# A change to a kernel

A Trainium2 kernel in Tile. Each change is traced through the code before it is run; then its result is given, and at the end why.

## The inputs

From the reference program:

~~~python
D_MODEL = 1024
BATCH = 1
SEQ = 1024
DEPTH = 1
N_GROUPS = 4
GROUP_W = D_MODEL // N_GROUPS
MIX_W = N_GROUPS * GROUP_W
HEADS = 4
HEAD_DIM = GROUP_W // HEADS
Q_BLOCK = 128
EPS = 1e-6
NSA_KV_DIM = HEAD_DIM
CMP_LEN = 32
CMP_STRIDE = 16
CMP_HIDDEN = 256
SLC_BLOCK = 64
SLC_TOPK = 16
WINDOW = 512
N_NSA_BRANCH = 3
DIFF_QK_DIM = HEAD_DIM // 2
DIFF_V_DIM = HEAD_DIM
RET_CHUNK = 128
SSM_HEAD_DIM = HEAD_DIM
SSM_HEADS = GROUP_W // SSM_HEAD_DIM
SSM_GROUPS = 2
SSM_STATE = 128
CONV_W = 4
CONV_CH = GROUP_W + 2 * SSM_GROUPS * SSM_STATE
SSM_CHUNK = 128
N_ALIBI_HEADS = 2 * HEADS
IN_W = sum(w for _, w in IN_LAYOUT)
kernel_name = "hymba_nsa_diff_retnet_ssd_trunk"
_first_inputs = setup_inputs
_narrow_inputs = setup_inputs
~~~

The reference program's inputs, by name, type and shape:

~~~text
x: float32 [1, 1024, 1024]
norm_w: float32 [1, 1024]
w_in: float32 [1, 1024, 3984]
w_out: float32 [1, 1024, 1024]
nsa_pe_k: float32 [1, 32, 64]
nsa_pe_v: float32 [1, 32, 64]
nsa_w_ck1: float32 [1, 2048, 256]
nsa_w_ck2: float32 [1, 256, 64]
nsa_w_cv1: float32 [1, 2048, 256]
nsa_w_cv2: float32 [1, 256, 64]
diff_lam_q1: float32 [1, 32]
diff_lam_k1: float32 [1, 32]
diff_lam_q2: float32 [1, 32]
diff_lam_k2: float32 [1, 32]
diff_subln_w: float32 [1, 64]
ret_gn_w: float32 [1, 256]
ssm_conv_w: float32 [1, 4, 768]
ssm_conv_b: float32 [1, 768]
ssm_dt_bias: float32 [1, 4]
ssm_A_log: float32 [1, 4]
ssm_D: float32 [1, 4]
ssm_norm_w: float32 [1, 256]
final_norm_w: float32 [1024]
~~~

## The kernel

This version passes the check below. Parts that the changes do not touch are left out, as marked.

~~~python
import math
from contextlib import ExitStack
import numpy as np
import concourse.bass as bass
import concourse.tile as tile
from concourse import mybir
from concourse._compat import with_exitstack
F32 = mybir.dt.float32
F32R = mybir.dt.float32r
BF16 = mybir.dt.bfloat16
AF = mybir.ActivationFunctionType
ALU = mybir.AluOpType
AX = mybir.AxisListType.X
PSUM = bass.MemoryType.PSUM
S = 1024
D = 1024
P = 128
NT = S // P
# ... lines 19 to 25 left out
OFF = {}
# ... lines 27 to 31 left out
    OFF[_n] = _o
    _o += _w
def shape_constants():
# ... lines 35 to 52 left out
    ret = np.concatenate([dec.reshape(P, -1), xi.reshape(P, -1), zeta, cd], axis=1)
# ... lines 54 to 65 left out
def merge(*streams):
    live = [[g, float(n), 0] for g, n in streams]
    while live:
        s = min(live, key=lambda e: e[2] / e[1])
        try:
            next(s[0])
            s[2] += 1
        except StopIteration:
            live.remove(s)
def run(g):
    for _ in g:
        pass
def chain(*gens):
    for g in gens:
        yield from g
@with_exitstack
def hybrid_trunk_kernel(ctx: ExitStack, tc: tile.TileContext, a, out, dbg=None):
    nc = tc.nc
    V, A, T, G, SP = nc.vector, nc.scalar, nc.tensor, nc.gpsimd, nc.sync
# ... lines 85 to 95 stand in the diff
    def sb(tag, shape, dt=F32):
        uid[0] += 1
        name = f"{tag}{uid[0]}"
        if tag in rings:
            return rings[tag].tile(shape, dt, name=name, padded_shape=[P] + list(shape[1:]))
        assert slots[tag], tag + " has no free slot"
        s = slots[tag].pop(0)
        t = s.tile(shape, dt, name=name)
        held[t.tensor.name] = (tag, s)
        return t
    def free(*tiles):
        for t in tiles:
            tag, s = held.pop(t.tensor.name)
# ... lines 109 to 115 stand in the diff
    def bc(ap, n):
        return ap[:, :, None].to_broadcast([ap.shape[0], ap.shape[1], n])
    tri = const("tri", [P, 3, P])
    SP.dma_start(tri, a["c_tri"].rearrange("p (a b) -> p a b", a=3))
    ident, tri_le, tri_gt = tri[:, 0, :], tri[:, 1, :], tri[:, 2, :]
# ... lines 121 to 124 left out
    for n, cnt in NVEC:
        vofs[n] = r
        src = a[n][0]
        if len(src.shape) == 1:
            src = src.rearrange("(r c) -> r c", c=P)
        elif src.shape[1] == 64:
            src = src.rearrange("(r two) c -> r (two c)", two=2)
        else:
            src = src.rearrange("w (r c) -> (w r) c", c=P)
# ... lines 134 to 143 left out
        xx = sb("P", [P, D])
# ... lines 145 to 148 left out
    pv = ps("mm", [P, P])
# ... lines 150 to 156 left out
    def rsqrt_mean(dst, ssq, n):
        V.tensor_scalar(dst, ssq, 1.0 / n, EPS, op0=ALU.mult, op1=ALU.add)
        G.tensor_tensor(dst, dst, mhalf[:, :dst.shape[-1]], op=ALU.pow)
    h_hi = [sb("h", [P, S], F32R) for _ in range(NK)]
    h_lo = [sb("h", [P, S], F32R) for _ in range(NK)]
    for u in range(2):
        for t in range(4 * u, 4 * u + 4):
            if u:
# ... lines 165 to 171 stand in the diff
            rsqrt_mean(ss[:, 1:2], ss[:, 0:1], D)
            V.tensor_scalar(xt[t], xt[t], ss[:, 1:2], None, op0=ALU.mult)
        for k in range(NK):
            pt = ps("PT", [P, 512])
            for q in range(4):
                T.transpose(pt[:, q * P:(q + 1) * P], xt[4 * u + q][:, k * P:(k + 1) * P], ident)
            hs = slice(u * 512, u * 512 + 512)
            A.activation(h_hi[k][:, hs], pt, AF.Copy, scale=vcol("norm_w", k))
# ... lines 180 to 186 stand in the diff
    m_causal, m_lower, m_causal_t = mk[:, 0:P], mk[:, P:2 * P], mk[:, 2 * P:3 * P]
    m_cmp = mk[:, 3 * P:].rearrange("p (i n) -> p i n", n=64)
    ident_bf = const("ident_bf", [P, P], BF16)
    V.tensor_copy(ident_bf, ident)
    ones = const("ones", [P, P])
    G.memset(ones, 1.0)
    cret = const("cret", [P, 512 + 256 + 4 + 2])
    SP.dma_start(cret, a["c_ret"])
# ... lines 195 to 197 left out
    def weights(w, cols):
        c = sum(n for _, n in cols)
        step = 8 if c <= 128 else 4
        parts = []
        for k0 in range(0, NK, step):
            raw = sb("wraw", [P, step, c])
            o = 0
            for off, n in cols:
                SP.dma_start(raw[:, :, o:o + n], w[:, k0:k0 + step, off:off + n])
# ... lines 207 to 213 stand in the diff
    def proj_t(cols, evac):
        w = weights(w_in, cols)
        for u in range(2):
            hs = slice(u * 512, u * 512 + 512)
            p = ps("mm", [P, 512])
            for k in range(NK):
                T.matmul(p, w[k][0], h_hi[k][:, hs], start=(k == 0), stop=False)
                T.matmul(p, w[k][1], h_hi[k][:, hs], start=False, stop=False)
                T.matmul(p, w[k][0], h_lo[k][:, hs], start=False, stop=(k == NK - 1))
                if k == 3:
                    yield
            evac(u, p)
            yield
    def proj_n(cols, evac):
        c = sum(n for _, n in cols)
        w = weights(w_in, cols)
        for t in range(NT):
            hs = slice(t * P, (t + 1) * P)
            p = ps("mm", [P, c])
            for k in range(NK):
                T.matmul(p, h_hi[k][:, hs], w[k][0], start=(k == 0), stop=False)
                T.matmul(p, h_hi[k][:, hs], w[k][1], start=False, stop=False)
                T.matmul(p, h_lo[k][:, hs], w[k][0], start=False, stop=(k == NK - 1))
            evac(t, p)
            yield
    def split(hi, lo, src, scale=1.0):
        A.activation(hi, src, AF.Copy, scale=scale)
        if scale == 1.0:
            V.tensor_tensor(lo, src, hi.bitcast(F32), op=ALU.subtract)
        else:
# ... lines 244 to 255 stand in the diff
    for i, n in enumerate(("diff_lam_q1", "diff_lam_k1", "diff_lam_q2", "diff_lam_k2")):
        SP.dma_start(lamt[:, i, :], a[n].to_broadcast([P, 32]))
    lam = const("lam", [P, 4])
    V.tensor_tensor(lamt[:, 0:3:2, :], lamt[:, 0:3:2, :], lamt[:, 1:4:2, :], op=ALU.mult)
    V.tensor_reduce(lam[:, 0:2], lamt[:, 0:3:2, :], axis=AX, op=ALU.add)
    A.activation(lam[:, 0:2], lam[:, 0:2], AF.Exp)
# ... lines 262 to 291 stand in the diff
            yield c0, e
            c0 = e
    def softmax_rows(s, n, nm, den, pt):
        V.tensor_reduce(nm, s[:, :n], axis=AX, op=ALU.max, negate=True)
        A.activation(pt[:, :n], s[:, :n], AF.Exp, bias=nm, scale=1.0, accum_out=den)
    def transposed_pv(o, blocks, first, last):
        done = 0
        i = 0
        while i < len(blocks):
            grp, cols = [], 0
# ... lines 302 to 306 left out
            pt = ps("PT", [P, 512])
# ... lines 308 to 310 left out
            hi, lo = sb("pth", [P, 512], F32R), sb("ptl", [P, 512], F32R)
            split(hi[:kk, :cols], lo[:kk, :cols], pt[:kk, :cols])
            for (vv, pb), c in grp:
                w = len(pb) * P
                oc = slice(pb[0][0], pb[0][0] + w)
                done += 1
                T.matmul(o[:, oc], vv, hi[:kk, c:c + w], start=(first and done == 1), stop=False)
                T.matmul(o[:, oc], vv, lo[:kk, c:c + w], start=False, stop=(last and done == len(blocks)))
            yield
    r0 = const("r0", [P, NT, 4])
# ... lines 321 to 329 stand in the diff
                n = (i + 1) * P
# ... lines 331 to 337 stand in the diff
                    T.matmul(s[:, i * P:n], ident_bf, m_causal, start=False, stop=True)
                    pp = sb("P", [P, S])
                    softmax_rows(s, n, st[:, m:m + 1], st[:, 2 + m:3 + m], pp)
                    pm.append(pp)
                V.tensor_scalar(st[:, 2:4], st[:, 2:4], 1e-30, None, op0=ALU.max)
                V.reciprocal(st[:, 4:6], st[:, 2:4])
                V.tensor_copy(r0[:, i, h:h + 1], st[:, 4:5])
                V.scalar_tensor_tensor(st[:, 6:7], st[:, 5:6], neglam, st[:, 2:3], op0=ALU.mult, op1=ALU.mult)
                V.scalar_tensor_tensor(pm[0][:, :n], pm[1][:, :n], st[:, 6:7], pm[0][:, :n],
                                       op0=ALU.mult, op1=ALU.add)
                pa.append(pm[0])
                yield
            o = ps("O", [P, 256])
# ... lines 351 to 364 stand in the diff
    def diff_finish():
        for t in range(NT):
            p = ps("PT", [P, 256])
            for j in range(2):
                T.transpose(p[:, j * P:(j + 1) * P], y_diff[j][:, t * P:(t + 1) * P], ident)
            y, sq, st = sb("t", [P, 4, 64]), sb("t", [P, 4, 64]), sb("sm", [P, 8])
            V.tensor_tensor(y, p.rearrange("p (h d) -> p h d", h=4), bc(r0[:, t, :], 64), op=ALU.mult)
            G.tensor_tensor(sq, y, y, op=ALU.mult)
            V.tensor_reduce(st[:, 0:4], sq, axis=AX, op=ALU.add)
            rsqrt_mean(st[:, 4:8], st[:, 0:4], 64)
            V.tensor_tensor(y, y, bc(st[:, 4:8], 64), op=ALU.mult)
            SP.dma_start(d_diff[t * P:(t + 1) * P, :].rearrange("p (h d) -> p h d", h=4), y)
            yield
        free(y_diff[0], y_diff[1])
    dtt = const("dtt", [P, 10, 32])
    ex = const("ex", [P, 3, 32])
    hst = const("hst", [P, 2, P])
    dskip = const("dskip", [P, 4])
    cwh = const("cwh", [P, 30])
    def ssd_prep():
        b = const("ssmb", [P, 8])
        SP.dma_start(b[:, 0:4], a["ssm_dt_bias"].to_broadcast([P, 4]))
        SP.dma_start(b[:, 4:8], a["ssm_A_log"].to_broadcast([P, 4]))
        SP.dma_start(dskip, a["ssm_D"].to_broadcast([P, 4]))
        V.tensor_scalar(cwh, vec[:, vofs["ssm_conv_w"]:vofs["ssm_conv_w"] + 30], 0.5, None, op0=ALU.mult)
        A.activation(b[:, 4:8], b[:, 4:8], AF.Exp)
        V.tensor_scalar(b[:, 4:8], b[:, 4:8], -1.0, None, op0=ALU.mult)
        u, w, e, r, s, s2, acc, dt, da, dd = [dtt[:, i, :] for i in range(10)]
        def hb(ap):
            return ap[:, None, :].to_broadcast([P, NT, 4])
        def v3(ap):
            return ap.rearrange("p (c h) -> p c h", h=4)
        V.tensor_tensor(v3(u), dtraw, hb(b[:, 0:4]), op=ALU.add)
        V.scalar_tensor_tensor(w, u, -1.0, u, op0=ALU.mult, op1=ALU.max)
        A.activation(e, w, AF.Exp, scale=-1.0)
        V.tensor_scalar(w, e, 2.0, None, op0=ALU.add)
        V.reciprocal(r, w)
        V.tensor_tensor(s, e, r, op=ALU.mult)
        V.tensor_tensor(s2, s, s, op=ALU.mult)
        V.tensor_scalar(acc, s2, 1.0 / 17, None, op0=ALU.mult)
        for d in (15, 13, 11, 9, 7, 5, 3):
            V.scalar_tensor_tensor(acc, acc, 1.0 / d, s2, op0=ALU.add, op1=ALU.mult)
        V.scalar_tensor_tensor(acc, acc, 1.0, s, op0=ALU.add, op1=ALU.mult)
        V.tensor_scalar(w, u, 0.0, None, op0=ALU.max)
        V.scalar_tensor_tensor(dt, acc, 2.0, w, op0=ALU.mult, op1=ALU.add)
        V.tensor_tensor(v3(da), v3(dt), hb(b[:, 4:8]), op=ALU.mult)
        p = ps("PT", [P, 96])
        T.matmul(p[:, 0:32], tri_le, da, start=True, stop=True)
        T.matmul(p[:, 32:64], tri_gt, da, start=True, stop=True)
        T.matmul(p[:, 64:96], ones, da, start=True, stop=True)
        A.activation(ex, p.rearrange("p (a c) -> p a c", a=3), AF.Exp)
# ... lines 416 to 454 stand in the diff
            xs = sb("t", [P, 2, 2, 64])
            V.tensor_tensor(xs[:, 0], xn, bc(dt[:, hc], 64), op=ALU.mult)
            G.tensor_tensor(xs[:, 1], xn, bc(dd[:, hc], 64), op=ALU.mult)
            tr = sb("t", [P, 2, P])
            for h in range(2):
                V.tensor_scalar(tr[:, h, :], tri_le, da[:, c * 4 + 2 * g + h:c * 4 + 2 * g + h + 1], None,
                                op0=ALU.mult)
            p2 = ps("PT", [P, 2, P])
            T.matmul(p2, tri_gt, tr, start=True, stop=False)
            T.matmul(p2, ident_bf, m_causal_t[:, None, :].to_broadcast([P, 2, P]), start=False, stop=True)
            seg = sb("t", [P, 2, P])
# ... lines 466 to 472 stand in the diff
            hv = hst[:, g, :].rearrange("p (h d) -> p h d", h=2)
            V.tensor_tensor(hv, hv, bc(ex[:, 2, hc], 64), op=ALU.mult)
            V.tensor_tensor(hst[:, g, :], hst[:, g, :], p3[:, 256:384], op=ALU.add)
            y = sb("t", [P, 2, 2, 64])
            V.tensor_tensor(y[:, 0], p3[:, 128:256].rearrange("p (h d) -> p h d", h=2), bc(ex[:, 0, hc], 64),
                            op=ALU.mult)
            G.tensor_tensor(y[:, 1], xn, bc(dskip[:, 2 * g:2 * g + 2], 64), op=ALU.mult)
            G.tensor_tensor(y[:, 0], y[:, 0], y[:, 1], op=ALU.add)
# ... lines 481 to 505 stand in the diff
            T.transpose(p1[:, 1, :], k, ident)
            for h in range(2):
                hs = slice(64 * h, 64 * h + 64)
                pw = p1[:, 0, :] if h == 0 else ps("PT", [P, P])
                T.matmul(pw, k[hs, :], q[hs, :], start=True, stop=True)
# ... lines 511 to 517 left out
            p2 = ps("PT", [P, 2, P])
# ... lines 519 to 523 left out
            for h in range(2):
                hs = slice(64 * h, 64 * h + 64)
# ... lines 526 to 528 left out
            st = sb("sm", [P, 8])
            pv = p2[:, 0, :].rearrange("p (h d) -> p h d", h=2)
            V.tensor_reduce(st[:, 0:2], pv, axis=AX, op=ALU.add)
            V.tensor_scalar(st[:, 0:2], st[:, 0:2], 1.0 / 64, None, op0=ALU.mult)
            V.tensor_tensor(o[:, 0], pv, bc(st[:, 0:2], 64), op=ALU.subtract)
            G.tensor_tensor(o[:, 1], o[:, 0], o[:, 0], op=ALU.mult)
            V.tensor_reduce(st[:, 2:4], o[:, 1], axis=AX, op=ALU.add)
            rsqrt_mean(st[:, 4:6], st[:, 2:4], 64)
# ... lines 537 to 559 stand in the diff
        for t in range(4):
            kb = 4 * u + t
            pt = ps("PT", [P, P])
# ... lines 563 to 585 stand in the diff
        A.activation(ev, p, AF.Copy)
# ... lines 587 to 593 stand in the diff
                SP.dma_start(kvs[n][64:128, 0:511], src[:, 1:512])
            else:
                SP.dma_start(kvs[n][64:128, 511:1023], src)
    k1c = const("k1c", [P, 64], F32R)
# ... lines 598 to 611 stand in the diff
                    s = src[:, :, 2 * jj:2 * jj + 1]
                else:
                    s = kvs[n][:, 16:1024].rearrange("p (n l) -> p n l", l=16)[:, :, 2 * jj - 16:2 * jj - 15]
                G.tensor_scalar(blk[:, jj, 0:63], s.rearrange("p n l -> p (n l)"),
# ... lines 616 to 630 stand in the diff
                V.tensor_tensor(hid[:, half, :], p, th[:, 0, :], op=ALU.mult)
                yield
            free(blk)
            p = ps("mm", [P, 64])
            if n == "k":
                for half in range(2):
                    T.matmul(p[0:64, :], w2[:, half, :], hid[:, half, :], start=(half == 0), stop=(half == 1))
# ... lines 638 to 640 left out
            else:
                for half in range(2):
                    T.matmul(p[0:64, :], hid[:, half, :], w2[:, half, :], start=(half == 0), stop=(half == 1))
                split(vvc[:, 0:64], vvc[:, 64:128], p[0:64, :])
            yield
    y_nsa = {}
    def gate_prep():
        A.activation(gates, gates, AF.Tanh, scale=0.5)
# ... lines 649 to 661 stand in the diff
                T.matmul(s[:, n, :], q2[h][:, qs], k2c, start=False, stop=(n == 1))
            V.tensor_reduce(st[:, 0:2], s, axis=AX, op=ALU.max, negate=True)
            V.tensor_scalar(st[:, 0:2], st[:, 0:2], 1e30, None, op0=ALU.min)
            pc = sb("t", [P, 2, 64])
            for n in range(2):
                A.activation(pc[:, n, :], s[:, n, :], AF.Exp, bias=st[:, n:n + 1], scale=1.0,
# ... lines 668 to 670 left out
            V.tensor_tensor(st[:, 4:6], st[:, 4:6], gates[:, i, 6 * hp:6 * hp + 6:3], op=ALU.mult)
            V.tensor_tensor(pc, pc, bc(st[:, 4:6], 64), op=ALU.mult)
            yield from transposed_pv(o, [(vvc, [(n * P, pc[:, n, :]) for n in range(2)])], True, False)
            for bi, b in enumerate(("win", "slc")):
                b0 = max(0, i - 4) if b == "win" else 0
                n = (i + 1 - b0) * P
# ... lines 677 to 683 stand in the diff
                        diag = c1 == n
                        T.matmul(s[:, c0:c1], q1[h][:, qs], k1[b][:, kc], start=True, stop=False)
                        T.matmul(s[:, c0:c1], q2[h][:, qs], k2[b][:, kc], start=False, stop=not (lower or diag))
# ... lines 687 to 690 left out
                    pt = sb("P", [P, S])
                    softmax_rows(s, n, st[:, m:m + 1], st[:, 2 + m:3 + m], pt)
                    pp.append(pt)
                V.tensor_scalar(st[:, 2:4], st[:, 2:4], 1e-30, None, op0=ALU.max)
                V.reciprocal(st[:, 4:6], st[:, 2:4])
# ... lines 696 to 702 stand in the diff
                yield from transposed_pv(o, blocks, False, b == "slc")
            tmp = sb("t", [P, P])
            for m in range(2):
                hs = slice(m * 64, m * 64 + 64)
                A.activation(tmp[hs, :], o[64:128, m * P:(m + 1) * P], AF.Copy)
                V.tensor_tensor(y_nsa[hp][hs, qs], o[0:64, m * P:(m + 1) * P], tmp[hs, :], op=ALU.add)
            yield
        for h in (2 * hp, 2 * hp + 1):
            free(q1[h], q2[h])
        if hp == 1:
# ... lines 713 to 725 stand in the diff
        th = sb("t", [P, 256])
        A.activation(th, p, AF.Tanh, scale=0.5)
        V.scalar_tensor_tensor(th, th, 1.0, p, op0=ALU.add, op1=ALU.mult)
        SP.dma_start(d_zs[t * P:(t + 1) * P, :], th)
    mix_hi, mix_lo = {}, {}
    def mix_tiles(ct):
# ... lines 732 to 738 stand in the diff
        mix_tiles(hp)
        for u in range(2):
# ... lines 741 to 747 stand in the diff
        wv = const("wv%d" % base, [P, 2])
        for j in range(2):
            s, f = scal(j)
# ... lines 751 to 760 stand in the diff
                for t in range(4):
                    A.activation(zr[:, t, :], yr[:, t, :], AF.Square, accum_out=st[:, t:t + 1])
                rsqrt_mean(st[:, 4:8], st[:, 0:4], 256)
                V.tensor_tensor(yr, yr, bc(st[:, 4:8], 256), op=ALU.mult)
                free(zr)
            for j in range(2):
                p = ps("PT", [P, 512])
                for t in range(4):
                    T.transpose(p[:, t * P:(t + 1) * P], yr[:, t, j * P:(j + 1) * P], ident)
                if base == 6:
                    A.activation(mix_hi[6 + j][:, us], p, AF.Copy, scale=wv[:, j:j + 1])
                    V.scalar_tensor_tensor(mix_lo[6 + j][:, us], p, wv[:, j:j + 1],
                                           mix_hi[6 + j][:, us].bitcast(F32), op0=ALU.mult, op1=ALU.subtract)
                else:
# ... lines 775 to 786 stand in the diff
        for c in range(4):
            w = weights(w_out, [(c * 256, 256)])
            cs = slice(c * 256, c * 256 + 256)
            for t in range(NT):
                hs = slice(t * P, (t + 1) * P)
                p = ps("mm" if t % 2 else "O", [P, 256])
# ... lines 793 to 798 left out
                A.activation(junk, res[t][:, cs], AF.Square, accum_out=sq[t][:, c:c + 1])
                if c == 3:
                    V.tensor_reduce(sq[t][:, 4:5], sq[t][:, 0:4], axis=AX, op=ALU.add)
                    rsqrt_mean(sq[t][:, 5:6], sq[t][:, 4:5], D)
                    V.scalar_tensor_tensor(res[t], res[t], sq[t][:, 5:6], fw, op0=ALU.mult, op1=ALU.mult)
                    SP.dma_start(out[0, hs, :], res[t])
# ... lines 805 to 842 stand in the diff
    run(mix_rows(2, d_diff, lambda j: (vcol("subln", 0), 0.5 * (1.0 - LAM_INIT))))
    for hp in range(2):
        run(mix_nsa(hp))
    run(out_proj())
# ... lines 847 to 849 left out
def kernel(**inputs):
    import concourse.bacc as bacc
    from concourse.bass_utils import run_bass_kernel_spmd
# ... lines 853 to 855 left out
    given.update(shape_constants())
    for n, v in given.items():
# ... lines 858 to 864 stand in the diff
~~~

## The check

Each version is built for the chip and then run in the instruction-level simulator with its race detector on. The run must end, and the outputs must be finite and agree with the reference within bounds. A version can fail by a data race, a semaphore race, a deadlock, NaN or inf, wrong values, a read of memory that it has not written, or a refusal by the build. The simulator fills memory that was never written with NaN and refuses most reads of bytes that still belong to an earlier tile. Tile gives a tile its slot at its first write; tiles of one tag take their slots in the order in which the code first writes them, while other ready work may be reordered; a deadlock over slots is found when the kernel is built.

## Change 1, to the kernel above

~~~diff
--- before.py
+++ after.py
@@ -85,11 +85,11 @@
     pool = ctx.enter_context(tc.tile_pool(name="sb", bufs=1))
     psum = ctx.enter_context(tc.tile_pool(name="ps", bufs=1, space=PSUM))
     dram = ctx.enter_context(tc.tile_pool(name="dr", bufs=1, space=bass.MemoryType.DRAM))
-    RINGS = dict(wraw=(1, 4352), whi=(2, 4352), wlo=(2, 4352), ev=(3, 2048), P=(5, 4096), pth=(2, 2048),
-                 ptl=(2, 2048), t=(6, 1024), sm=(32, 32))
-    SLOTS = dict(h=16, stk=8, vv=4, m=5)
+    RINGS = dict(wraw=(1, 4352), whi=(2, 4352), wlo=(2, 4352), ev=(4, 2048), P=(6, 4096), pth=(2, 2048),
+                 ptl=(2, 2048), t=(6, 1024), sm=(32, 32), cin=(2, 2080), ch=(3, 1536))
+    SLOTS = dict(h=16, b=13)
     rings = {n: pool.ring(b * sz, name="r_" + n) for n, (b, sz) in RINGS.items()}
-    slots = {n: [pool.ring(4128 if n == "m" else 4096, name=f"s_{n}{i}") for i in range(c)]
+    slots = {n: [pool.ring(4096, name=f"s_{n}{i}") for i in range(c)]
              for n, c in SLOTS.items()}
     held = {}
     uid = [0]
@@ -109,7 +109,7 @@
             slots[tag].append(s)
     def const(name, shape, dt=F32):
         return pool.tile(shape, dt, name=name, tag=name, bufs=1)
-    PSB = dict(S=2, PT=2, O=1, mm=1)
+    PSB = dict(S1=1, S2=1, PT=2, O=1, mm=2)
     def ps(tag, shape):
         uid[0] += 1
         return psum.tile(shape, F32, name=f"{tag}{uid[0]}", tag=tag, bufs=PSB[tag])
@@ -165,7 +165,7 @@
                 xx = sb("P", [P, D])
                 SP.dma_start(xx, x[t * P:(t + 1) * P, :])
                 xt.append(xx)
-            sq = sb("m", [P, D])
+            sq = sb("b", [P, D])
             ss = sb("sm", [P, 2])
             A.activation(sq, xt[t], AF.Square, accum_out=ss[:, 0:1])
             free(sq)
@@ -180,7 +180,7 @@
             V.scalar_tensor_tensor(h_lo[k][:, hs], pt, vcol("norm_w", k), h_hi[k][:, hs].bitcast(F32),
                                    op0=ALU.mult, op1=ALU.subtract)
     mk = const("mk", [P, 3 * P + NT * 64], BF16)
-    mkf = sb("m", [P, 3 * P + NT * 64])
+    mkf = sb("b", [P, 3 * P + NT * 64])
     SP.dma_start(mkf, a["c_masks"])
     G.tensor_scalar(mk, mkf, 1.0, 0.0, op0=ALU.mult, op1=ALU.add)
     free(mkf)
@@ -207,7 +207,7 @@
                 o += n
             hi = sb("whi", [P, step, c], F32R)
             lo = sb("wlo", [P, step, c], F32R)
-            G.tensor_scalar(hi, raw, 1.0, 0.0, op0=ALU.mult, op1=ALU.add)
+            A.activation(hi, raw, AF.Copy)
             G.tensor_tensor(lo, raw, hi.bitcast(F32), op=ALU.subtract)
             parts.append((hi, lo))
         return [(parts[k // step][0][:, k % step, :], parts[k // step][1][:, k % step, :]) for k in range(NK)]
@@ -244,12 +244,14 @@
             V.scalar_tensor_tensor(lo, src, scale, hi.bitcast(F32), op0=ALU.mult, op1=ALU.subtract)
     def move(dst, src):
         SP.dma_start(dst.bitcast(F32), src.bitcast(F32))
-    vvd = [sb("vv", [P, NT, P], F32R) for _ in range(4)]
     gates = const("gates", [P, NT, 12])
     dtraw = const("dtraw", [P, NT, 4])
+    d_vd = dram.tile([P, 4, NT, P], F32R, name="d_vd")
     def evac_n1(t, p):
-        for h in range(4):
-            split(vvd[h][:, t, 0:64], vvd[h][:, t, 64:128], p[:, h * 64:h * 64 + 64])
+        st = sb("ev", [P, 4, P], F32R)
+        pv = p[:, 0:256].rearrange("p (h d) -> p h d", h=4)
+        split(st[:, :, 0:64], st[:, :, 64:128], pv)
+        move(d_vd[:, :, t, :], st)
         V.tensor_copy(gates[:, t, :], p[:, 256:268])
         V.tensor_copy(dtraw[:, t, :], p[:, 268:272])
     lamt = sb("t", [P, 4, 32])
@@ -262,30 +264,35 @@
     V.tensor_tensor(lam[:, 2:3], lam[:, 1:2], lam[:, 0:1], op=ALU.subtract)
     V.tensor_scalar(lam[:, 2:3], lam[:, 2:3], -LAM_INIT, None, op0=ALU.add)
     neglam = lam[:, 2:3]
-    qa, ka = {}, {}
-    def evac_diff(kind, j):
-        store = qa if kind == "q" else ka
-        scale = 32.0 ** -0.5 if kind == "q" else 1.0
+    d_kaug = dram.tile([64, S], F32R, name="d_kaug")
+    d_qaug = dram.tile([8, 64, S], F32R, name="d_qaug")
+    G.dma_start(d_kaug, a["c_kaug"])
+    G.dma_start(d_qaug, a["c_qaug"])
+    qa, ka, vd = {}, {}, {}
+    def stack_store(name, n):
+        return dram.tile([2, n, S], F32R, name=name)
+    d_dq, d_dk, d_nq = (stack_store("d_" + n, 256) for n in ("dq", "dk", "nq"))
+    d_nk = stack_store("d_nk", P)
+    def evac_split(store, j, scale=1.0):
         def f(u, p):
             hi, lo = sb("ev", [P, 512], F32R), sb("ev", [P, 512], F32R)
             split(hi, lo, p, scale)
-            us = slice(u * 512, u * 512 + 512)
-            for m in range(4):
-                h = 2 * j + m // 2
-                if u == 0:
-                    d = sb("stk", [P, S], F32R)
-                    store[h, m % 2] = d
-                    G.dma_start(d[96:128, :], a["c_qaug"][4 + h, 0:32, :] if kind == "q" else a["c_kaug"][0:32, :])
-                d = store[h, m % 2]
-                ms = slice(32 * m, 32 * m + 32)
-                move(d[0:32, us], hi[ms, :])
-                if kind == "q":
-                    move(d[32:64, us], hi[ms, :])
-                    move(d[64:96, us], lo[ms, :])
-                else:
-                    move(d[32:64, us], lo[ms, :])
-                    move(d[64:96, us], hi[ms, :])
+            for i, e in enumerate((hi, lo)):
+                move(store[i, j * P:(j + 1) * P, u * 512:u * 512 + 512], e)
         return f
+    def load_diff(h):
+        vd[h] = sb("b", [P, NT, P], F32R)
+        move(vd[h], d_vd[:, h])
+        for m in range(2):
+            rs = slice(64 * h + 32 * m, 64 * h + 32 * m + 32)
+            q, k = sb("b", [P, S], F32R), sb("b", [P, S], F32R)
+            qa[h, m], ka[h, m] = q, k
+            for i, (a_, b_) in enumerate(((0, 0), (0, 1), (1, 0))):
+                ds_ = slice(32 * i, 32 * i + 32)
+                move(k[ds_, :], d_dk[b_, rs, :])
+                move(q[ds_, :], d_dq[a_, rs, :])
+            move(q[96:128, :], d_qaug[4 + h, 0:32, :])
+            move(k[96:128, :], d_kaug[0:32, :])
     def score_chunks(c0, c1):
         while c0 < c1:
             e = min(c1, (c0 // 512 + 1) * 512)
@@ -321,9 +328,14 @@
     y_diff = {}
     def diff_head(h):
         j, h2 = divmod(h, 2)
+        if h == 0:
+            load_diff(0)
         if h2 == 0:
-            y_diff[j] = sb("m", [P, S])
+            y_diff[j] = sb("b", [P, S])
         for ip in range(4):
+            if ip == 2 and h < 3:
+                need("diff1" if h else "diff0")
+                load_diff(h + 1)
             pair = (2 * ip, 2 * ip + 1)
             pa = []
             for i in pair:
@@ -331,7 +343,7 @@
                 st = sb("sm", [P, 8])
                 pm = []
                 for m in range(2):
-                    s = ps("S", [P, S])
+                    s = ps("S1", [P, 512]) if n <= 512 else ps("S2", [P, S])
                     for c0, c1 in score_chunks(0, n):
                         T.matmul(s[:, c0:c1], qa[h, m][:, i * P:(i + 1) * P], ka[h, m][:, c0:c1],
                                  start=True, stop=(c1 < n))
@@ -351,14 +363,14 @@
             blocks = []
             for kb in range(pair[1] + 1):
                 pb = [(n * P, pa[n][:, kb * P:(kb + 1) * P]) for n in range(2) if kb <= pair[n]]
-                blocks.append((vvd[h][:, kb, :], pb))
+                blocks.append((vd[h][:, kb, :], pb))
             yield from transposed_pv(o, blocks, True, True)
             tmp = sb("t", [P, 256])
             hs = slice(h2 * 64, h2 * 64 + 64)
             A.activation(tmp[hs, :], o[64:128, :], AF.Copy)
             V.tensor_tensor(y_diff[j][hs, ip * 256:(ip + 1) * 256], o[0:64, :], tmp[hs, :], op=ALU.add)
             yield
-        free(qa[h, 0], qa[h, 1], ka[h, 0], ka[h, 1], vvd[h])
+        free(qa[h, 0], qa[h, 1], ka[h, 0], ka[h, 1], vd[h])
     d_diff = dram.tile([S, 256], F32, name="d_diff")
     d_ret = dram.tile([S, 256], F32, name="d_ret")
     d_ssm = dram.tile([S, 256], F32, name="d_ssm")
@@ -416,39 +428,39 @@
         V.tensor_tensor(dd, dt, ex[:, 1, :], op=ALU.mult)
         V.memset(hst, 0.0)
         yield
-    conv_out = {}
+    d_conv = dram.tile([6, P, S], F32, name="d_conv")
     def evac_conv(i):
         st = {}
         def f(u, p):
+            cin = sb("cin", [P, 516])
             if u == 0:
-                st["cin"] = sb("m", [P, 4 + S])
-                conv_out[i] = sb("m", [P, S])
-                V.memset(st["cin"][:, 0:4], 0.0)
-            cin, o = st["cin"], conv_out[i]
-            b = u * 512
-            A.activation(cin[:, 4 + b:4 + b + 512], p, AF.Copy)
-            acc = o[:, b:b + 512]
-            A.activation(acc, cin[:, 4 + b:4 + b + 512], AF.Identity, bias=cwh[:, 24 + i:25 + i],
-                         scale=cwh[:, 18 + i:19 + i])
+                V.memset(cin[:, 0:4], 0.0)
+            else:
+                V.tensor_copy(cin[:, 0:4], st["cin"][:, 512:516])
+            st["cin"] = cin
+            A.activation(cin[:, 4:516], p, AF.Copy)
+            acc = sb("ev", [P, 512])
+            A.activation(acc, cin[:, 4:516], AF.Identity, bias=cwh[:, 24 + i:25 + i], scale=cwh[:, 18 + i:19 + i])
             for w in range(3):
-                V.scalar_tensor_tensor(acc, cin[:, 1 + w + b:1 + w + b + 512], cwh[:, 6 * w + i:6 * w + i + 1],
+                V.scalar_tensor_tensor(acc, cin[:, 1 + w:513 + w], cwh[:, 6 * w + i:6 * w + i + 1],
                                        acc, op0=ALU.mult, op1=ALU.add)
             th = sb("ev", [P, 512])
             A.activation(th, acc, AF.Tanh)
             V.scalar_tensor_tensor(acc, th, 1.0, acc, op0=ALU.add, op1=ALU.mult)
-            if u == 1:
-                free(cin)
+            SP.dma_start(d_conv[i, :, u * 512:u * 512 + 512], acc)
         return f
     def ssd_group(g):
-        xT, bT, cT = conv_out[g], conv_out[2 + g], conv_out[4 + g]
         dt, da, dd = dtt[:, 7, :], dtt[:, 8, :], dtt[:, 9, :]
         for c in range(NT):
             cs = slice(c * P, (c + 1) * P)
             hc = slice(c * 4 + 2 * g, c * 4 + 2 * g + 2)
+            ch = sb("ch", [P, 3, P])
+            SP.dma_start(ch, d_conv[g:6:2, :, cs].rearrange("a p c -> p a c"))
+            xT, bT, cT = ch[:, 0, :], ch[:, 1, :], ch[:, 2, :]
             p1 = ps("PT", [P, 384])
-            T.transpose(p1[:, 0:128], xT[:, cs], ident)
-            T.transpose(p1[:, 128:256], bT[:, cs], ident)
-            T.matmul(p1[:, 256:384], bT[:, cs], cT[:, cs], start=True, stop=True)
+            T.transpose(p1[:, 0:128], xT, ident)
+            T.transpose(p1[:, 128:256], bT, ident)
+            T.matmul(p1[:, 256:384], bT, cT, start=True, stop=True)
             xb = sb("t", [P, 2, P])
             A.activation(xb, p1[:, 0:256].rearrange("p (a c) -> p a c", a=2), AF.Copy)
             xn = xb[:, 0, :].rearrange("p (h d) -> p h d", h=2)
@@ -466,7 +478,7 @@
             A.activation(seg, p2, AF.Exp)
             V.tensor_tensor(seg, p1[:, None, 256:384].to_broadcast([P, 2, P]), seg, op=ALU.mult)
             p3 = ps("PT", [P, 384])
-            T.matmul(p3[:, 128:256], cT[:, cs], hst[:, g, :], start=True, stop=True)
+            T.matmul(p3[:, 128:256], cT, hst[:, g, :], start=True, stop=True)
             T.matmul(p3[:, 256:384], xb[:, 1, :], xs[:, 1], start=True, stop=True)
             for h in range(2):
                 T.matmul(p3[:, h * 64:h * 64 + 64], seg[:, h, :], xs[:, 0, h, :], start=True, stop=True)
@@ -481,25 +493,27 @@
             V.tensor_tensor(y[:, 0], p3[:, 0:128].rearrange("p (h d) -> p h d", h=2), y[:, 0], op=ALU.add)
             SP.dma_start(d_ssm[cs, g * P:(g + 1) * P].rearrange("p (h d) -> p h d", h=2), y[:, 0])
             yield
-        free(xT, bT, cT)
-    rq, rk, rv = {}, {}, {}
-    def evac_copy(store, j):
+    d_rqk = dram.tile([2, 2, P, S], F32, name="d_rqk")
+    d_rv = dram.tile([S, 256], F32, name="d_rv")
+    def evac_rqk(i, j):
         def f(u, p):
-            if u == 0:
-                store[j] = sb("m", [P, S])
-            A.activation(store[j][:, u * 512:u * 512 + 512], p, AF.Copy)
+            e = sb("ev", [P, 512])
+            A.activation(e, p, AF.Copy)
+            SP.dma_start(d_rqk[i, j, :, u * 512:u * 512 + 512], e)
         return f
     def evac_rv(t, p):
-        if t % 4 == 0:
-            rv[t // 4] = sb("m", [P, 4, 256])
-        A.activation(rv[t // 4][:, t % 4, :], p, AF.Copy)
+        e = sb("ev", [P, 256])
+        A.activation(e, p, AF.Copy)
+        SP.dma_start(d_rv[t * P:(t + 1) * P, :], e)
     sbd = const("sbd", [P, P])
     def ret_pair(j):
         V.memset(sbd, 0.0)
         for c in range(NT):
             cs = slice(c * P, (c + 1) * P)
-            q, k = rq[j][:, cs], rk[j][:, cs]
-            v = rv[c // 4][:, c % 4, j * P:(j + 1) * P]
+            ch = sb("ch", [P, 3, P])
+            SP.dma_start(ch[:, 0:2, :], d_rqk[:, j, :, cs].rearrange("a p c -> p a c"))
+            SP.dma_start(ch[:, 2, :], d_rv[cs, j * P:(j + 1) * P])
+            q, k, v = ch[:, 0, :], ch[:, 1, :], ch[:, 2, :]
             v3 = v.rearrange("p (h d) -> p h d", h=2)
             w = sb("t", [P, 2, P])
             p1 = ps("PT", [P, 2, P])
@@ -537,23 +551,15 @@
             V.tensor_tensor(o[:, 0], o[:, 0], bc(st[:, 4:6], 64), op=ALU.mult)
             SP.dma_start(d_ret[cs, j * P:(j + 1) * P].rearrange("p (h d) -> p h d", h=2), o[:, 0])
             yield
-        free(rq[j], rk[j])
-        if j == 1:
-            free(rv[0], rv[1])
     q1, q2, k1, k2 = {}, {}, {}, {}
     vvs = {}
-    def evac_nsa_k(u, p):
-        hi, lo = sb("ev", [P, 512], F32R), sb("ev", [P, 512], F32R)
-        split(hi, lo, p)
-        us = slice(u * 512, u * 512 + 512)
-        for b, n in enumerate(("slc", "win")):
-            if u == 0:
-                k1[n], k2[n] = sb("vv", [P, S], F32R), sb("vv", [P, S], F32R)
-                G.dma_start(k2[n][64:128, :], a["c_kaug"])
-            bs = slice(64 * b, 64 * b + 64)
-            move(k1[n][0:64, us], hi[bs, :])
-            move(k1[n][64:128, us], lo[bs, :])
-            move(k2[n][0:64, us], hi[bs, :])
+    def load_nsa_k(n):
+        bs = slice(64, 128) if n == "win" else slice(0, 64)
+        k1[n], k2[n] = sb("b", [P, S], F32R), sb("b", [P, S], F32R)
+        move(k1[n][0:64, :], d_nk[0, bs, :])
+        move(k1[n][64:128, :], d_nk[1, bs, :])
+        move(k2[n][0:64, :], d_nk[0, bs, :])
+        move(k2[n][64:128, :], d_kaug)
     def evac_nsa_v(u, p):
         vt = sb("ev", [P, 512])
         A.activation(vt, p, AF.Copy)
@@ -563,23 +569,15 @@
             T.transpose(pt, vt[:, t * P:(t + 1) * P], ident)
             for b, n in enumerate(("slc", "win")):
                 if kb == 0:
-                    vvs[n] = sb("m", [P, NT, P], F32R)
+                    vvs[n] = sb("b", [P, NT, P], F32R)
                 split(vvs[n][:, kb, 0:64], vvs[n][:, kb, 64:128], pt[:, b * 64:b * 64 + 64])
-    def evac_nsa_q(j):
-        def f(u, p):
-            hi, lo = sb("ev", [P, 512], F32R), sb("ev", [P, 512], F32R)
-            split(hi, lo, p, 0.125)
-            us = slice(u * 512, u * 512 + 512)
-            for h2 in range(2):
-                h = 2 * j + h2
-                if u == 0:
-                    q1[h], q2[h] = sb("stk", [P, S], F32R), sb("stk", [P, S], F32R)
-                    G.dma_start(q2[h][64:128, :], a["c_qaug"][h])
-                hs = slice(64 * h2, 64 * h2 + 64)
-                move(q1[h][0:64, us], hi[hs, :])
-                move(q1[h][64:128, us], hi[hs, :])
-                move(q2[h][0:64, us], lo[hs, :])
-        return f
+    def load_nsa_q(h):
+        q1[h], q2[h] = sb("b", [P, S], F32R), sb("b", [P, S], F32R)
+        hs = slice(64 * h, 64 * h + 64)
+        move(q1[h][0:64, :], d_nq[0, hs, :])
+        move(q1[h][64:128, :], d_nq[0, hs, :])
+        move(q2[h][0:64, :], d_nq[1, hs, :])
+        move(q2[h][64:128, :], d_qaug[h])
     kvs = {}
     def evac_cmp(u, p):
         ev = sb("ev", [P, 512])
@@ -587,7 +585,7 @@
         b = u * 512
         for i, n in enumerate("kv"):
             if u == 0:
-                kvs[n] = sb("m", [P, S])
+                kvs[n] = sb("b", [P, S])
             src = ev[64 * i:64 * i + 64, :]
             SP.dma_start(kvs[n][0:64, b:b + 512], src)
             if u == 0:
@@ -598,14 +596,14 @@
     k2c = const("k2c", [P, 64], F32R)
     vvc = const("vvc", [64, P], F32R)
     def compress():
+        w2, hid = const("cw2", [P, 2, 64]), const("chid", [P, 2, 64])
         G.dma_start(k2c[64:128, :], a["c_kaugc"])
         for n in "kv":
-            blk = sb("m", [P, 16, 64])
+            blk = sb("b", [P, 16, 64])
             V.memset(blk[:, :, 63:64], 0.0)
             src = kvs[n][:, 0:1008].rearrange("p (n l) -> p n l", l=16)
             pe = vofs["nsa_pe_" + n]
             w1 = a["nsa_w_c%s1" % n][0].rearrange("(j p) c -> p j c", p=P)
-            w2 = sb("t", [P, 2, 64])
             SP.dma_start(w2, a["nsa_w_c%s2" % n][0].rearrange("(j p) c -> p j c", p=P))
             for jj in range(16):
                 if jj < 8:
@@ -616,15 +614,15 @@
                                 vec[:, pe + jj:pe + jj + 1], None, op0=ALU.add)
             free(kvs[n])
             yield
-            hid = sb("t", [P, 2, 64])
             for half in range(2):
                 p = ps("mm", [P, 64])
-                for q in range(4):
-                    wt = sb("whi" if q % 2 else "wlo", [P, 4, P])
-                    SP.dma_start(wt, w1[:, 4 * q:4 * q + 4, half * P:(half + 1) * P])
-                    for jj in range(4):
-                        T.matmul(p, wt[:, jj, :], blk[:, 4 * q + jj, :], start=(q + jj == 0),
-                                 stop=(q == 3 and jj == 3))
+                for q in range(2):
+                    wt = sb("b", [P, 8, P])
+                    SP.dma_start(wt, w1[:, 8 * q:8 * q + 8, half * P:(half + 1) * P])
+                    for jj in range(8):
+                        T.matmul(p, wt[:, jj, :], blk[:, 8 * q + jj, :], start=(q + jj == 0),
+                                 stop=(q == 1 and jj == 7))
+                    free(wt)
                 th = sb("t", [P, 2, 64])
                 A.activation(th[:, 0, :], p, AF.Tanh, scale=0.5)
                 V.tensor_scalar(th[:, 0, :], th[:, 0, :], 0.5, 0.5, op0=ALU.mult, op1=ALU.add)
@@ -649,13 +647,13 @@
         V.tensor_scalar(gates, gates, 0.5, 0.5, op0=ALU.mult, op1=ALU.add)
         yield
     def nsa_pair(hp):
-        y_nsa[hp] = sb("m", [P, S])
+        y_nsa[hp] = sb("b", [P, S])
         for i in range(NT):
             qs = slice(i * P, (i + 1) * P)
             heads = (2 * hp, 2 * hp + 1)
             o = ps("O", [P, 256])
             st = sb("sm", [P, 8])
-            s = ps("S", [P, 2, 64])
+            s = ps("S1", [P, 2, 64])
             T.matmul(s, ident_bf, m_cmp[:, i:i + 1, :].to_broadcast([P, 2, 64]), start=True, stop=False)
             for n, h in enumerate(heads):
                 T.matmul(s[:, n, :], q1[h][:, qs], k1c, start=False, stop=False)
@@ -677,7 +675,7 @@
                 st = sb("sm", [P, 8])
                 pp = []
                 for m, h in enumerate(heads):
-                    s = ps("S", [P, S])
+                    s = ps("S1", [P, 512]) if n <= 512 else ps("S2", [P, S])
                     for c0, c1 in score_chunks(0, n):
                         kc = slice(b0 * P + c0, b0 * P + c1)
                         lower = b == "win" and i >= 4 and c0 == 0
@@ -696,7 +694,7 @@
                 gi = 6 * hp + (2 if b == "win" else 1)
                 V.tensor_tensor(st[:, 4:6], st[:, 4:6], gates[:, i, gi:gi + 4:3], op=ALU.mult)
                 for m in range(2):
-                    G.tensor_scalar(pp[m][:, :n], pp[m][:, :n], st[:, 4 + m:5 + m], None, op0=ALU.mult)
+                    (G if m else V).tensor_scalar(pp[m][:, :n], pp[m][:, :n], st[:, 4 + m:5 + m], None, op0=ALU.mult)
                 yield
                 blocks = [(vvs[b][:, b0 + kb, :], [(m * P, pp[m][:, kb * P:(kb + 1) * P]) for m in range(2)])
                           for kb in range(n // P)]
@@ -713,13 +711,13 @@
             for b in ("win", "slc"):
                 free(k1[b], k2[b], vvs[b])
     z = {}
+    d_z = dram.tile([6, P, S], F32, name="d_z")
     def evac_z(ct):
         def f(u, p):
-            if u == 0:
-                z[ct] = sb("stk", [P, S])
             th = sb("ev", [P, 512])
             A.activation(th, p, AF.Tanh, scale=0.5)
-            V.scalar_tensor_tensor(z[ct][:, u * 512:u * 512 + 512], th, 1.0, p, op0=ALU.add, op1=ALU.mult)
+            V.scalar_tensor_tensor(th, th, 1.0, p, op0=ALU.add, op1=ALU.mult)
+            SP.dma_start(d_z[ct, :, u * 512:u * 512 + 512], th)
         return f
     d_zs = dram.tile([S, 256], F32, name="d_zs")
     def evac_zs(t, p):
@@ -732,7 +730,8 @@
         mix_hi[ct], mix_lo[ct] = sb("h", [P, S], F32R), sb("h", [P, S], F32R)
     def gated_split(ct, us, src, scal):
         pr = sb("ev", [P, 512])
-        V.scalar_tensor_tensor(pr, src, scal, z[ct][:, us], op0=ALU.mult, op1=ALU.mult)
+        SP.dma_start(pr, d_z[ct, :, us])
+        V.scalar_tensor_tensor(pr, src, scal, pr, op0=ALU.mult, op1=ALU.mult)
         A.activation(mix_hi[ct][:, us], pr, AF.Copy)
         G.tensor_tensor(mix_lo[ct][:, us], pr, mix_hi[ct][:, us].bitcast(F32), op=ALU.subtract)
     def mix_nsa(hp):
@@ -741,7 +740,7 @@
             us = slice(u * 512, u * 512 + 512)
             gated_split(hp, us, y_nsa[hp][:, us], 0.5)
             yield
-        free(y_nsa[hp], z[hp])
+        free(y_nsa[hp])
     def mix_rows(base, src, scal):
         for j in range(2):
             mix_tiles(base + j)
@@ -751,10 +750,10 @@
             V.tensor_scalar(wv[:, j:j + 1], s, f, None, op0=ALU.mult)
         for u in range(2):
             us = slice(u * 512, u * 512 + 512)
-            yr = sb("m", [P, 4, 256])
+            yr = sb("b", [P, 4, 256])
             SP.dma_start(yr, src[us, :].rearrange("(t p) c -> p t c", p=P))
             if base == 6:
-                zr = sb("m", [P, 4, 256])
+                zr = sb("b", [P, 4, 256])
                 SP.dma_start(zr, d_zs[us, :].rearrange("(t p) c -> p t c", p=P))
                 V.scalar_tensor_tensor(yr, yr, 0.5, zr, op0=ALU.mult, op1=ALU.mult)
                 st = sb("sm", [P, 8])
@@ -775,12 +774,10 @@
                     gated_split(base + j, us, p, wv[:, j:j + 1])
                 yield
             free(yr)
-        if base != 6:
-            free(z[base], z[base + 1])
     def out_proj():
-        fw = sb("m", [P, D])
+        fw = sb("b", [P, D])
         SP.dma_start(fw, a["final_norm_w"][None, :].to_broadcast([P, D]))
-        res = [sb("P" if t < 5 else "vv", [P, D]) for t in range(NT)]
+        res = [sb("P" if t < 5 else "b", [P, D]) for t in range(NT)]
         for t in range(NT):
             SP.dma_start(res[t], x[t * P:(t + 1) * P, :])
         sq = [const("osq%d" % t, [P, 8]) for t in range(NT)]
@@ -805,38 +802,72 @@
                 yield
     def cols(name, i=0):
         return [(OFF[name] + i * P, P)]
+    def pt(name, j, evac):
+        return proj_t(cols(name, j), evac)
     run(proj_n([(OFF["diff_v"], 256), (OFF["gate"], 12), (OFF["dt"], 4)], evac_n1))
-    run(proj_t(cols("diff_q"), evac_diff("q", 0)))
-    run(proj_t(cols("diff_k"), evac_diff("k", 0)))
-    def ssm_stream():
-        yield from ssd_prep()
-        for g in range(2):
-            for i in (g, 2 + g, 4 + g):
-                yield from proj_t(cols("xbc", i), evac_conv(i))
-            yield from ssd_group(g)
-    run(chain(diff_head(0), diff_head(1)))
-    run(ssm_stream())
-    run(proj_t(cols("diff_q", 1), evac_diff("q", 1)))
-    run(proj_t(cols("diff_k", 1), evac_diff("k", 1)))
-    run(chain(diff_head(2), diff_head(3)))
-    run(diff_finish())
-    run(proj_n([(OFF["ret_v"], 256)], evac_rv))
-    for j in range(2):
-        run(proj_t(cols("ret_q", j), evac_copy(rq, j)))
-        run(proj_t(cols("ret_k", j), evac_copy(rk, j)))
-        run(ret_pair(j))
-    run(proj_n([(OFF["ssm_z"], 256)], evac_zs))
-    run(proj_t([(OFF["k_cmp"], 128)], evac_cmp))
-    run(compress())
-    run(proj_t([(OFF["k_slc"], 64), (OFF["k_win"], 64)], evac_nsa_k))
-    run(proj_t([(OFF["v_slc"], 64), (OFF["v_win"], 64)], evac_nsa_v))
-    run(gate_prep())
-    for j in range(2):
-        run(proj_t(cols("nsa_q", j), evac_nsa_q(j)))
-        run(nsa_pair(j))
-    for ct, n in ((2, "diff_z"), (4, "ret_z"), (0, "nsa_z")):
+    run(pt("diff_q", 0, evac_split(d_dq, 0, 32.0 ** -0.5)))
+    run(pt("diff_k", 0, evac_split(d_dk, 0)))
+    conv = {i: pt("xbc", i, evac_conv(i)) for i in range(6)}
+    done = set()
+    def projections():
+        yield from conv[0]
+        yield from conv[2]
+        yield from conv[4]
+        done.add("conv0")
+        run(ssd_prep())
+        run(gate_prep())
+        yield from pt("diff_q", 1, evac_split(d_dq, 1, 32.0 ** -0.5))
+        yield from pt("diff_k", 1, evac_split(d_dk, 1))
+        done.add("diff1")
+        yield from conv[1]
+        yield from conv[3]
+        yield from conv[5]
+        done.add("conv1")
+        yield from proj_n([(OFF["ret_v"], 256)], evac_rv)
         for j in range(2):
-            run(proj_t(cols(n, j), evac_z(ct + j)))
+            yield from pt("ret_q", j, evac_rqk(0, j))
+            yield from pt("ret_k", j, evac_rqk(1, j))
+        done.add("ret")
+        yield from proj_t([(OFF["k_cmp"], 128)], evac_cmp)
+        done.add("cmp")
+        yield from proj_t([(OFF["k_slc"], 64), (OFF["k_win"], 64)], evac_split(d_nk, 0))
+        yield from pt("nsa_q", 0, evac_split(d_nq, 0, 0.125))
+        yield from proj_t([(OFF["v_slc"], 64), (OFF["v_win"], 64)], evac_nsa_v)
+        yield from pt("nsa_q", 1, evac_split(d_nq, 1, 0.125))
+        done.add("nsa")
+        yield from proj_n([(OFF["ssm_z"], 256)], evac_zs)
+        for ct, n in ((4, "ret_z"), (2, "diff_z"), (0, "nsa_z")):
+            for j in range(2):
+                yield from pt(n, j, evac_z(ct + j))
+    proj = projections()
+    done.add("diff0")
+    def need(what):
+        while what not in done:
+            next(proj)
+    def consumers():
+        for h in range(4):
+            if h == 2:
+                need("conv0")
+                yield from ssd_group(0)
+            yield from diff_head(h)
+        need("conv1")
+        yield from ssd_group(1)
+        need("ret")
+        yield from ret_pair(0)
+        yield from ret_pair(1)
+        need("cmp")
+        yield from compress()
+        yield from diff_finish()
+        need("nsa")
+        for n in ("win", "slc"):
+            load_nsa_k(n)
+        load_nsa_q(0)
+        load_nsa_q(1)
+        yield from nsa_pair(0)
+    merge((consumers(), 200), (proj, 108))
+    load_nsa_q(2)
+    load_nsa_q(3)
+    run(nsa_pair(1))
     free(*h_hi, *h_lo)
     run(mix_rows(6, d_ssm, lambda j: (vcol("ssm_norm_w", j), 1.0)))
     run(mix_rows(4, d_ret, lambda j: (vcol("ret_gn_w", j), 0.5)))
@@ -858,7 +889,7 @@
         arrays[f"in_{n}_dram"] = v
         aps[n] = nc.dram_tensor(f"in_{n}_dram", v.shape, mybir.dt.from_np(v.dtype), kind="ExternalInput").ap()
     out = nc.dram_tensor("out_0_dram", (1, S, D), F32, kind="ExternalOutput").ap()
-    with tile.TileContext(nc) as tc:
+    with tile.TileContext(nc, schedule_with_timeline_sim=True) as tc:
         hybrid_trunk_kernel(tc, aps, out)
     r = run_bass_kernel_spmd(nc, [arrays], core_ids=[0])
     return r.results[0]["out_0_dram"]
~~~

### Trace

1. Hunks in the diff's order.
- `RINGS`/`SLOTS`: ev 3→4, P 5→6, new rings cin and ch; stk, vv and m become one tag `b` of 13 slots of 4096 B.
- `PSB`: S becomes S1 and S2 with one buffer each; mm 1→2.
- `sq` and `mkf` move to `b`.
- `weights`: the `hi` copy moves from GpSimd to ScalarE.
- `evac_n1` stores diff values to DRAM `d_vd`.
- `d_kaug`, `d_qaug`, `d_dq`, `d_dk`, `d_nq`, `d_nk`; `evac_split` stores, `load_diff` reloads.
- `diff_head`: prefetch of the next head, S1/S2 chosen by `n`, `vd[h]`.
- `evac_conv`: `cin` of [P, 516] per half, result to `d_conv`; `ssd_group` reloads through `ch`.
- Retention q, k, v pass through `d_rqk`, `d_rv` and `ch`.
- `load_nsa_k`, `load_nsa_q` replace direct evacuation; `vvs` and `kvs` move to `b`.
- `compress`: `w2`, `hid` become constants; `wt` is [P, 8, P] in `b`.
- `nsa_pair`: S1/S2, one scaling moved to VectorE.
- `z` passes through `d_z`; mix and output tiles move to `b`.
- Driver: `projections()` merged with `consumers()`; new schedule flag.

2. PSUM banks. S1 [P, 512] fp32 is 1 bank, S2 [P, 1024] is 2, PT is 2×1, O is 1, mm is 2×1. The sum is 8, and the Trainium skill's page "PSUM — Partial Sum Buffer" gives 8 banks per partition. With one S2 buffer, each `s` is consumed by `softmax_rows` before the next `ps("S2", ...)`, so the single slot returns. For the window at i=4..7, n = 640 > 512 selects S2.

3. SBUF. New rings: 4352 + 8704 + 8704 + 8192 + 24576 + 4096 + 4096 + 6144 + 1024 + 4160 + 4608 = 78656 B. Slots: 29 × 4096 = 118784. `cw2` and `chid` add 1024. Total 198464. The same items before: 63744 + 114688 + 20640 = 199072. The new total is 608 B smaller. Tile sizes: `cin` 2064 ≤ 2080, `ch` 1536, `st` in ev 2048, `wt` 4096, `mkf` 896 × 4 = 3584.

4. Can `assert slots[tag]` fire for `b`? Head 0: 5 loaded, `y_diff[0]` makes 6, `load_diff(1)` makes 11, the free leaves 6. Head 1 peaks at 11. Head 2: `y_diff[1]` makes 7, `load_diff(3)` makes 12, the free leaves 7. After head 3, 2 remain. The projection stream must not take 2 slots at the peak of 12. `proj_t` yields 4 times, so `evac_cmp` first runs at projection step 12 + 8 + 12 + 8 + 16 + 2 = 58. The grouping lines of `transposed_pv` are left out; with 512 columns per group a head is about 22 steps, and head 2 ends near consumer step 74. At the ratio 108/200 that is projection step 40, plus about 5 steps pulled by `need("diff1")`, well short of 58. In `compress`: 2 + 2 `kvs` + 2 `vvs` + `blk` + `wt` = 8. NSA: 2 + 4 + 4 + 1 = 11, then 7 + 4 + 1 = 12. The count stays within 13.

5. DRAM round trips, writer before reader in code order. `d_vd`, and rows 0:128 of `d_dq` and `d_dk`, are written by the three `run(...)` calls before the merge. `load_diff(0)` reads rows 0:64 and `load_diff(1)` rows 64:128. `load_diff(2)` reads rows 128:192 after `need("diff1")`. `ssd_group(0)` reads `d_conv[0:6:2]` = 0, 2, 4 after `need("conv0")`; group 1 reads 1, 3, 5 after `need("conv1")`. `ret_pair` follows `need("ret")`, and the NSA loads follow `need("nsa")`. `d_z` and `d_zs` are complete when `merge` has exhausted `proj`. The casts to float32r for `d_kaug` and `d_qaug` are issued from GpSimd, the queue that the Trainium skill's page "DMA: Bandwidth & Descriptors" requires for a cast; `move` bitcasts both sides to F32, so it casts nothing.

6. Convolution halo. At u=0 `cin[:, 0:4]` is zeroed and columns 4:516 hold tokens 0..511. At u=1 `st["cin"][:, 512:516]` holds tokens 508..511 and is copied to the second ring slot. Taps read `cin[:, 1 + w:513 + w]`, the same window as before. The indices agree.

7. The reads of `cwh`. `evac_conv` contains `A.activation(acc, cin[:, 4:516], AF.Identity, bias=cwh[:, 24 + i:25 + i], scale=cwh[:, 18 + i:19 + i])` and three `V.scalar_tensor_tensor` calls with `cwh[:, 6 * w + i:6 * w + i + 1]`. Who writes `cwh` first? `cwh = const("cwh", [P, 30])` only declares it. The one printed write is `V.tensor_scalar(cwh, vec[:, ...], 0.5, None, op0=ALU.mult)` inside `ssd_prep`. The removed `ssm_stream` began with `yield from ssd_prep()` and ran the convolutions after it. The new `projections()` runs `conv[0]`, `conv[2]`, `conv[4]`, and only then `run(ssd_prep())`. By hand: projection step 1 emits matmuls k=0..3 of `conv[0]`; step 2 finishes them and calls `evac(0, p)` with i=0, which reads columns 24, 18, 0, 6 and 12 of `cwh`. Steps 4, 6, 8, 10 and 12 repeat this for i=0, 2, 4. `ssd_prep` is traced in step 13. The write therefore follows six evacuations in code order and is tracked as a write after those reads, not as their producer. The reads for i=0, 2, 4 meet bytes that nothing wrote; only `conv[1]`, `conv[3]`, `conv[5]` see real weights. This holds on every schedule.

8. Other constants whose writers moved. `dtt`, `ex`, `hst` and `dskip` are read in `ssd_group(0)`; `done.add("conv0")` and `run(ssd_prep())` execute within one `next(proj)`, so they are written by then. `gate_prep` follows `evac_n1` and precedes `nsa_pair`. `w2` and `hid` are rewritten for "v" after the reads for "k".

9. Interleaving on shared tags. `proj_t` holds one mm tile across its yield at k=3, while `compress` takes mm tiles that are each read before its next yield; two buffers serve both. whi and wlo now belong to the projection stream alone until `out_proj`. Within the merge, O is used by the consumer stream only. The engine moves are legal: `A.activation(hi, raw, AF.Copy)` is SBUF to SBUF, and the VectorE scaling of `pp[0]` has one SBUF tensor and a pointer scalar. The name `pt` is rebound to a function after the top-level loop has finished using it.

10. Weighing. Space, slot counts and the DRAM round trips close. One fault is certain: `cwh` is read in the first evacuation of `conv[0]` before `ssd_prep` writes it. It comes at the second projection step, ahead of any possible trouble from later interleaving. Its consequence, NaN through `d_conv`, `d_ssm` and the output, would follow the unwritten read. The forecast is a failure on the read of never-written `cwh`, with a NaN report as the next most likely form.

Verdict before the run: it reads memory that it has not written, or goes out of bounds (chance of passing: 2 in 100).

### Result

The version read memory that it had not written, or went out of bounds.

~~~text
RuntimeError: Attempt to read data for sbuf tensor cwh_353 (id: 64) accessed memory that's uninitialized
~~~

## Trying a fix

Step 7 found this fault: `cwh_353` in the message is the tile of `cwh = const("cwh", [P, 30])`, read by `evac_conv` before `run(ssd_prep())` writes it. A repair must put that write ahead of `yield from conv[0]`; `ssd_prep`'s input `dtraw` is already written there.

~~~diff
--- before.py
+++ after.py
@@ -811,9 +811,9 @@
     done = set()
     def projections():
+        run(ssd_prep())
         yield from conv[0]
         yield from conv[2]
         yield from conv[4]
         done.add("conv0")
-        run(ssd_prep())
         run(gate_prep())
         yield from pt("diff_q", 1, evac_split(d_dq, 1, 32.0 ** -0.5))
~~~

With `run(ssd_prep())` first in `projections()`, `cwh` is written before all six convolutions, and `dtt`, `ex`, `hst` and `dskip` before `ssd_group(0)`. No tile is added, so the SBUF and PSUM totals stay. The one `PT` tile is read before the next yield. The remaining risk is a fault that the early stop hid, such as one in the merged streams or the DRAM round trips; a pass is likely. Chance of passing: 85 in 100.

The patched version passed the check.

The patched version passed, which confirms that writing `cwh` ahead of `conv[0]` clears the read and that no later fault stops this check; it was not run on a chip. The patch cures the fault and keeps the merged streams and the DRAM round trips. It gives up only the late place of `ssd_prep`, whose work is now traced before the first convolutions. By the same reasoning, calling `run(ssd_prep())` just before the merge would serve as well; that form was not run.

## Why change 1 failed

The rule comes from the code: a read traced before the only write of its tile has no producer, so no order of the ready work can supply the value. Before the change, `ssm_stream` protected these reads by beginning with `yield from ssd_prep()`. The message names no instruction; the reader is likely the `AF.Identity` activation in the first evacuation of `conv[0]`.

A chip would be harmed too (not run): three of the six convolutions would use whatever those bytes held as weights and bias, and the results feed `d_conv` and `d_ssm`.

The trace in hindsight. Step 7 decided it by asking who writes `cwh` first and finding the write after six evacuations.

Step 2's 8 banks recount. Step 3's sums recount (78656, 198464, 199072), and the run reaching the simulator settles space and the `b` slot count. Step 4's head length of "about 22 steps" rested on the left-out grouping lines of `transposed_pv` and was a guess. Step 7's single writer rested on printed lines alone; the message bears it out. Step 10's doubt between an unwritten read and a NaN report is settled as the read. The trace named no second fault, and the patched version keeps everything that steps 5, 6 and 9 cleared.

To carry over. When a change reorders the generators of a driver, list each constant tile that a moved preparation routine writes and confirm that its write is still traced before the first reader. A routine named for one stage, as `ssd_prep` is, may also fill tiles that an earlier stage reads.
